# A change to a kernel

A Trainium2 kernel in Tile. Each change is traced through the code before it is run; then its result is given, and at the end why.

## The inputs

From the reference program:

~~~python
D_MODEL = 2048
BATCH = 1
SEQ = 256
DEPTH = 1
N_META = 16
BLOCK_Q = 128
ATT_HEAD_DIM = 64
ATT_V_DIM = 2 * ATT_HEAD_DIM
ATT_WIDTH = D_MODEL // 2
N_ATT_HEADS = ATT_WIDTH // ATT_V_DIM
CONV_WIDTH = D_MODEL // 2
CONV_K = 3
N_BRANCH = 2
QK_WIDTH = N_ATT_HEADS * 2 * ATT_HEAD_DIM
IN_WIDTH = 3 * QK_WIDTH + 3 * CONV_WIDTH
D_FF = ((8 * D_MODEL // 3 + 255) // 256) * 256
RMS_EPS = 1e-6
NEG_INF = -1e30
kernel_name = "hybrid_diffattn_shortconv_macaron"
_drawn_inputs = setup_inputs
def setup_inputs(seed: int = 0) -> dict:
    key = jax.random.key(seed)
    ks = jax.random.split(key, 24)
    D, F = D_MODEL, D_FF
    def nrm(k, shape, scale):
        return jax.random.normal(k, shape, jnp.float32) * scale
    def gain(k, shape):
        return 1.0 + 0.02 * jax.random.normal(k, shape, jnp.float32)
    return {
        "x": nrm(ks[0], (BATCH, SEQ, D), 1.0),
        "meta_tokens": nrm(ks[1], (N_META, D), 1.0),
        "norm_ffn1": gain(ks[2], (DEPTH, D)),
        "ffn1_w_gu": nrm(ks[3], (DEPTH, D, 2 * F), D ** -0.5),
        "ffn1_w_down": nrm(ks[4], (DEPTH, F, D), F ** -0.5),
        "norm_mix": gain(ks[5], (DEPTH, D)),
        "w_in": nrm(ks[6], (DEPTH, D, IN_WIDTH), D ** -0.5),
        "conv_w": nrm(ks[7], (DEPTH, CONV_K, CONV_WIDTH), CONV_K ** -0.5),
        "lambda_q1": nrm(ks[8], (DEPTH, ATT_HEAD_DIM), 0.1),
        "lambda_k1": nrm(ks[9], (DEPTH, ATT_HEAD_DIM), 0.1),
        "lambda_q2": nrm(ks[10], (DEPTH, ATT_HEAD_DIM), 0.1),
        "lambda_k2": nrm(ks[11], (DEPTH, ATT_HEAD_DIM), 0.1),
        "subln": gain(ks[12], (DEPTH, ATT_V_DIM)),
        "w_branch": nrm(ks[13], (DEPTH, N_BRANCH, ATT_WIDTH, D), ATT_WIDTH ** -0.5),
        "w_gate": nrm(ks[14], (DEPTH, D, N_BRANCH * D), D ** -0.5),
        "w_out": nrm(ks[15], (DEPTH, D, D), D ** -0.5),
        "norm_ffn2": gain(ks[16], (DEPTH, D)),
        "ffn2_w_gu": nrm(ks[17], (DEPTH, D, 2 * F), D ** -0.5),
        "ffn2_w_down": nrm(ks[18], (DEPTH, F, D), F ** -0.5),
        "norm_final": gain(ks[19], (D,)),
    }
def setup_inputs(seed=0):
    import zlib
    import numpy as np
    out = dict(_drawn_inputs(seed))
    spreads = {}
    factors = {'norm_ffn1': 5.104,
     'norm_mix': 2.727,
     'lambda_k1': 8.0,
     'lambda_q2': 8.0,
     'subln': 8.0,
     'norm_ffn2': 8.0,
     'norm_final': 2.911}
    for name, (base, spread) in spreads.items():
        noise = np.random.default_rng([zlib.crc32(name.encode()), seed]).standard_normal(out[name].shape)
        drawn = base * np.exp(spread * noise) if base else spread * noise
        out[name] = __import__('jax').numpy.asarray(drawn.astype(out[name].dtype))
    for name, factor in factors.items():
        out[name] = (out[name] * factor).astype(out[name].dtype)
    return out
~~~

## The kernel

This version passes the check below. Parts that the changes do not touch are left out, as marked.

~~~python
import math
from contextlib import ExitStack
import concourse.bass as bass
import concourse.tile as tile
from concourse import mybir
from concourse._compat import with_exitstack
from concourse.masks import make_identity
F32 = mybir.dt.float32
F32R = mybir.dt.float32r
AF = mybir.ActivationFunctionType
ALU = mybir.AluOpType
AX = mybir.AxisListType
P = 128
D = 2048
SEQ = 256
NMETA = 16
T = SEQ + NMETA
F = 5632
DC = D // P
GC = 4
GW = GC * P
W2 = D // 2
NH = 8
HD = 64
EPS = 1e-6
NEG = -1e30
LAM_INIT = 0.8 - 0.6 * math.exp(-0.3 * 0)
KB = 2
W_BUFS = 3
# ... lines 30 to 42 stand in the diff
SHORT = "DDDSDS"
STEP = 6
SQUARES = {2: (0, 1), 4: (2, 3), 6: (4, 5), 8: (6, 7, 8), 10: (9, 10, 11), 12: (12, 13), 14: (14, 15)}
@with_exitstack
def decoder_layer(ctx: ExitStack, tc: tile.TileContext, t, out):
    nc = tc.nc
    const = ctx.enter_context(tc.tile_pool(name="const", bufs=1))
    wpool = ctx.enter_context(tc.tile_pool(name="w", bufs=W_BUFS))
    apool = ctx.enter_context(tc.tile_pool(name="a", bufs=N_ACT))
    tmp = ctx.enter_context(tc.tile_pool(name="tmp", bufs=2))
    spill = ctx.enter_context(tc.tile_pool(name="spill", bufs=1, space=bass.MemoryType.DRAM))
    psum = ctx.enter_context(tc.tile_pool(name="ps", bufs=8, space=bass.MemoryType.PSUM))
    def bank(name):
        return psum.tile([P, 512], F32, tag="acc", name=name)
    def wide(shape, name):
        return tmp.tile(shape, F32, tag="wide", bufs=3, name=name)
    def raw_tile(name):
        return wpool.tile([P, 2, GW], F32, tag="st", bufs=ST_BUFS, name=name)
    def ev(shape, name):
        return tmp.tile(shape, F32, tag="ev", bufs=N_EV, name=name)
    class Chain:
        def __init__(self, engine):
            self.engine, self.last = engine, None
        def __getattr__(self, name):
            f = getattr(self.engine, name)
            def run(*a, **k):
                r = f(*a, **k)
                if self.last is not None:
                    tc.add_manual_dep(
                        r.ins,
                        self.last.name,
                        mybir.DependencyInfo(mybir.DependencyClass.NoSync, mybir.DependencyReason.DATA),
                        reason="chain",
                    )
                self.last = r.ins
                return r
            return run
    sync = Chain(nc.sync)
    ident = const.tile([P, P], F32, name="ident")
    make_identity(nc, ident)
    act1, pe = Chain(nc.scalar), Chain(nc.tensor)
# ... lines 84 to 90 stand in the diff
            sync.dma_start(out=xin[q][i][:, f0 - q * W2 : f1 - q * W2], in_=x[i * P : (i + 1) * P, f0:f1])
    def load_xm(f0, f1):
        q = f0 // W2
        act1.dma_start(out=xm[q][:, f0 - q * W2 : f1 - q * W2], in_=t["meta_tokens"][:, f0:f1])
    ones = const.tile([P, P], F32, name="ones")
    nc.vector.memset(ones, 1.0)
    idle = wide([P, WARM_COLS], "idle")
    nc.vector.memset(idle, 1.0)
    load_x(0, KB * P)
    load_xm(0, GW)
    act1.dma_start(out=grow, in_=t["norm_ffn1"][0].rearrange("(c p) -> c p", p=P))
    act1.mul(ones[:, 0:1], ones[:, 0:1], 1.0)
    load_xm(GW, W2)
    load_xm(W2, D)
    warm = bank("warm")
    gp = bank("gp")
    def keep_warm(n):
        pe.matmul(warm[:, :n], ident, idle[:, :n], start=True, stop=True)
    for _ in range(WARM):
# ... lines 110 to 120 stand in the diff
        sync.dma_start(
            out=vrows[G_CONV:G_SUB, :], in_=t["conv_w"][0].rearrange("k (c p) -> (k c) p", p=P)
        )
        sync.dma_start(out=vrows[G_SUB:NV, :], in_=t["subln"])
        for i, n in enumerate(("lambda_q1", "lambda_k1", "lambda_q2", "lambda_k2")):
            sync.dma_start(out=lamv[:, i, :], in_=t[n][0:1, :].to_broadcast([P, HD]))
    mask = const.tile([P, T], F32, name="mask")
    nc.vector.memset(mask, 0.0)
    nc.gpsimd.affine_select(
        out=mask[:, T - P :],
        in_=mask[:, T - P :],
        compare_op=ALU.is_ge,
        fill=NEG,
        base=0,
        pattern=[[-1, P]],
        channel_multiplier=1,
    )
    gain1 = const.tile([P, DC], F32, name="gain1")
    nc.vector.tensor_copy(gain1, gp[:, :DC])
    vec = const.tile([P, NV], F32, name="vec")
    def col(i):
        return vec[:, i : i + 1]
    lam = const.tile([P, 1], F32, name="lam")
    subg = const.tile([P, 1], F32, name="subg")
    def make_vec():
        vp = bank("vp")
# ... lines 147 to 153 stand in the diff
        lexp = const.tile([P, 2], F32, name="lexp")
        nc.scalar.activation(lexp, ldot, AF.Exp)
        nc.vector.tensor_sub(lam, lexp[:, 0:1], lexp[:, 1:2])
        nc.vector.tensor_scalar_add(lam, lam, LAM_INIT)
        nc.vector.tensor_scalar_mul(subg, col(G_SUB), 1.0 - LAM_INIT)
    sF = [apool.tile([P, GC, T], F32, tag="act", name=f"s{g}") for g in range(DC // GC)]
    def s(c, t0, t1=T):
        return sF[c // GC][:, c % GC, t0:t1]
    class Act:
        def __init__(self, name, chunks, width):
            self.width = width
            self.tiles = [
                apool.tile([P, 2, 2, width], F32R, tag="act", name=f"{name}{g}") for g in range(chunks // 2)
            ]
        def both(self, c, t0, t1):
            return self.tiles[c // 2][:, c % 2, :, t0:t1]
        def part(self, c, lo, t0, t1):
            return self.tiles[c // 2][:, c % 2, lo, t0:t1]
    def split(act, g, src):
        for k in range(2):
            tl, f = act.tiles[2 * g + k], src[:, 2 * k : 2 * k + 2, :]
            nc.scalar.copy(out=tl[:, :, 0, :], in_=f)
            nc.vector.tensor_sub(tl[:, :, 1, :], f, tl[:, :, 0, :].bitcast(F32))
    def gain_split(h, c, gain, act=nc.scalar, dve=nc.vector):
        w = h.width
        hi, lo = h.part(c, 0, 0, w), h.part(c, 1, 0, w)
        act.mul(hi, s(c, T - w), gain)
        dve.scalar_tensor_tensor(
            out=lo, in0=s(c, T - w), scalar=gain, in1=hi.bitcast(F32), op0=ALU.mult, op1=ALU.subtract
        )
    class Norm:
        def __init__(self, n0, name):
            self.n0, self.name, self.ssq, self.act, self.dve = n0, name, None, nc.scalar, nc.vector
        def add(self, c):
            first = self.ssq is None
            if first:
                self.ssq = tmp.tile([P, T], F32, tag="ssq", name="ssq")
            sq = self.ssq if first else tmp.tile([P, T], F32, tag="sq", name="sq")
            self.act.activation(sq[:, self.n0 :], s(c, self.n0), AF.Square)
            if not first:
                self.last = self.dve.tensor_add(self.ssq[:, self.n0 :], self.ssq[:, self.n0 :], sq[:, self.n0 :])
        def end(self):
# ... lines 196 to 202 stand in the diff
        def end_tok(self):
            ms = const.tile([P, 2], F32, name="tms" + self.name)
            for i in range(2):
                ps = bank("ssq_ps")
                nc.tensor.matmul(
                    ps[:, :1], self.ssq[:, NMETA + i * P : NMETA + (i + 1) * P], ones[:, 0:1], start=True, stop=True
                )
                nc.vector.tensor_scalar(ms[:, i : i + 1], ps[:, :1], 1.0 / D, EPS, op0=ALU.mult, op1=ALU.add)
# ... lines 211 to 217 stand in the diff
        nc.vector.tensor_mul(a, a, ms)
        nc.vector.tensor_scalar(a, a, -0.5, 1.5, op0=ALU.mult, op1=ALU.add)
        nc.vector.tensor_mul(out_, out_, a)
    class Store:
        def __init__(self):
            self.units, self.kept, self.count, self.v = [], {}, -DC // KB, None
        def want(self, w, r0, c0, c1):
            key = (w.tensor.name, r0, c0)
            self.kept[key] = [spill.tile([P, 2 * GW], F32, name=f"sums{len(self.kept)}{n}") for n in "ab"]
            self.units.append((w, r0, c0, c1, self.kept[key]))
        def get(self, w, r0, c0):
            return self.kept.get((w.tensor.name, r0, c0))
        def tick(self):
            n = self.count % STEP
            self.count += 1
            if self.count <= 0:
                return
            if n == 0 and self.units:
                w, r0, c0, c1, _ = self.units[0]
                self.v = [raw_tile(n) for n in ("ur", "un")]
                for tl, cq in zip(self.v, (c0, c1)):
                    nc.sync.dma_start(
                        out=tl, in_=w[r0 : r0 + 2 * P, cq : cq + GW].rearrange("(c p) f -> p c f", p=P)
                    )
            if n == STEP // 2 and self.v:
                kept = self.units.pop(0)[-1]
                (r, x), self.v = self.v, None
                ta, tb = raw_tile("ua"), raw_tile("ub")
                added(nc.vector, r, x, ta, tb)
                for tl, to in zip((ta, tb), kept):
                    nc.gpsimd.dma_start(out=to, in_=tl.rearrange("p c f -> p (c f)"))
    def added(v, r, x, ta, tb):
        v.tensor_add(ta[:, 0, :], r[:, 0, :], x[:, 0, :])
        v.tensor_add(ta[:, 1, :], x[:, 1, :], x[:, 0, :])
        v.tensor_add(tb[:, 0, :], ta[:, 0, :], x[:, 1, :])
        v.tensor_add(tb[:, 1, :], tb[:, 0, :], r[:, 1, :])
    store = Store()
    pending = []
    side = []
    def linear(act, chunks, w, k0, c0, t0, t1, name, evict, before=None, side_at=(5, 9, 13), evict_at=EVICT_AT):
        n = t1 - t0
        kb = KB
        acc = [bank(f"{name}_{j}") for j in range(GC)]
        for b in range(0, len(chunks), kb):
            blk = chunks[b : b + kb]
            r0 = (k0 + blk[0]) * P
            wh = wpool.tile([P, kb, GW], F32R, tag="wh", name="wh")
            wl = wpool.tile([P, kb, GW], F32R, tag="wl", name="wl")
            m = len(blk)
            sw = raw_tile("st")[:, :m, :]
            src = w[r0 : r0 + m * P, c0 : c0 + GW].rearrange("(c p) f -> p c f", p=P)
            if before is not None:
                before.block(blk, src, sw, wh, wl)
            else:
                nc.sync.dma_start(out=sw, in_=src)
                nc.scalar.copy(out=wh[:, :m, :], in_=sw)
                nc.vector.tensor_sub(wl[:, :m, :], sw, wh[:, :m, :].bitcast(F32))
                store.tick()
            for i, c in enumerate(blk):
                first, last = b + i == 0, b + i == len(chunks) - 1
                for j in range(GC):
                    a, f = acc[j][:, :n], slice(j * P, (j + 1) * P)
                    if 2 * n <= 512:
                        nc.tensor.matmul(acc[j][:, : 2 * n], wh[:, i, f], act.both(c, t0, t1), start=first, stop=False)
                        continue
                    nc.tensor.matmul(a, wh[:, i, f], act.part(c, 0, t0, t1), start=first, stop=False)
                    nc.tensor.matmul(a, wh[:, i, f], act.part(c, 1, t0, t1), start=False, stop=False)
                    nc.tensor.matmul(a, wl[:, i, f], act.part(c, 0, t0, t1), start=False, stop=last)
                if 2 * n <= 512 and i == len(blk) - 1:
                    for k, ck in enumerate(blk):
                        for j in range(GC):
                            nc.tensor.matmul(
                                acc[j][:, :n], wl[:, k, j * P : (j + 1) * P], act.part(ck, 0, t0, t1),
                                start=False, stop=last and k == i,
                            )
                if before is not None and b + i == 0:
                    before.between()
                if b + i == evict_at:
                    flush()
                if b + i in side_at and side:
# ... lines 298 to 300 left out
    def total(ps, n):
        if 2 * n > 512:
            return ps[:, :n]
        b = ev([P, SEQ], "half")
# ... lines 305 to 312 left out
    def gate_up(h, half, w_gu, norm, n0, before=None):
        n = T - n0
        m = Act("m", len(half) * GC, n)
        for gi, g in enumerate(half):
            sg = wide([P, GC, T], "sg")
            def gate(pg, sg=sg):
                rstd = norm.rstd[:, n0:]
                for j in range(GC):
                    gs = ev([P, 2, T], "gs")
# ... lines 322 to 330 left out
            linear(h, list(range(DC)), w_gu, 0, g * GW, 0, n, "pg", gate, before=before)
            before = None
            linear(h, list(range(DC)), w_gu, 0, F + g * GW, 0, n, "pu", up)
# ... lines 334 to 349 left out
    class Pairs:
        def __init__(self, name, kinds):
            self.kinds, self.tiles, self.f = kinds, [], {}
            for g, kind in enumerate(kinds):
                if kind == "D":
# ... lines 355 to 374 left out
        def gained(self, c, gain):
            g, k = c // 2, c % 2
            if self.kinds[g] == "D":
# ... lines 378 to 409 left out
        def __init__(self, prep, products, room, after=()):
# ... lines 411 to 414 left out
        wh = wpool.tile([P, 2, GW], F32R, tag="wh", name="wh")
        wl = wpool.tile([P, 2, GW], F32R, tag="wl", name="wl")
        return wh, wl
    def cast(wt, sw):
        nc.scalar.copy(out=wt[0][:, : sw.shape[1], :], in_=sw)
    def rest(wt, sw):
        m = sw.shape[1]
        dve.tensor_sub(wt[1][:, :m, :], sw, wt[0][:, :m, :].bitcast(F32))
    class Mixed:
        def __init__(self, act, pairs, w, k0, c0, c1, name, evict, steps=(), hold=0):
            self.act, self.w, self.k0, self.c0, self.c1, self.name = act, w, k0, c0, c1, name
            self.kinds = ["D" if hold else act.kinds[g] for g in pairs]
            self.banks, self.count = {}, {}
            for kind in self.kinds:
                for n in ("C11", "C12", "C21") + (("D22",) if kind == "D" else ("P1", "P5", "P6", "P7")):
                    self.count[n] = self.count.get(n, 0) + (6 if kind == "D" else 3)
            self.whole = dict(self.count)
            self.slots = []
            for n, g in enumerate(pairs):
                if self.kinds[n] == "D":
                    self.direct(g, n >= len(pairs) - hold)
                else:
                    self.mixed(g, n > 0 and self.kinds[n - 1] == "D")
# ... lines 438 to 453 left out
        def load(self, g, k):
            st = raw_tile("st")
            rows, c0, c1 = self.rows(g, k, 1), self.c0, self.c1
            if c1 == c0 + GW:
                nc.sync.dma_start(out=st.rearrange("p q f -> p (q f)"), in_=rows[:, 0, c0 : c0 + 2 * GW])
            else:
                for q, cq in enumerate((c0, c1)):
                    nc.sync.dma_start(out=st[:, q, :], in_=rows[:, 0, cq : cq + GW])
            return st
        def product(self, n, lhs, wh, wl, f0=0, f1=GW):
# ... lines 464 to 495 left out
        def mixed(self, g, after_direct):
# ... lines 497 to 499 left out
            kept = store.get(self.w, (self.k0 + 2 * g) * P, self.c0)
            def load():
                r, x = v["sr"], v["sx"] = raw_tile("sr"), raw_tile("sx")
                nc.sync.dma_start(out=r, in_=self.rows(g)[:, :, self.c0 : self.c0 + GW])
                if kept is None:
                    nc.sync.dma_start(out=x, in_=self.rows(g)[:, :, self.c1 : self.c1 + GW])
            def adds():
                r, x = v["sr"], v["sx"]
                ta = v["ta"] = raw_tile("ta")
                if kept is None:
# ... lines 510 to 513 left out
            def adds2():
                r, x, ta = v["sr"], v["sx"], v["ta"]
                tb = v["tb"] = raw_tile("tb")
                if kept is None:
# ... lines 518 to 522 left out
            early = kept is None and after_direct
# ... lines 524 to 573 left out
        slots = [x for l in linears for x in l.slots]
        for n in range(ahead):
            slots[n].prep()
        for n, slot in enumerate(slots):
# ... lines 578 to 590 left out
    class Plain:
        def __init__(self, act, w, c0, name, evict, steps=()):
            self.acc, self.slots = [], []
            st = {}
            def prep(b):
                sw = raw_tile("st")
                nc.sync.dma_start(
                    out=sw, in_=w[b * P : (b + 2) * P, c0 : c0 + GW].rearrange("(c p) f -> p c f", p=P)
# ... lines 599 to 602 left out
            def products(b):
# ... lines 604 to 611 left out
                for i, j, f in blocks:
                    nc.tensor.matmul(
                        self.acc[j][:, :SEQ], wl[:, i, f], act.part(b + i, 0, 0, SEQ),
                        start=False, stop=b + i == DC - 1,
                    )
            for b in range(0, DC, 2):
# ... lines 618 to 622 left out
    class Evict:
        def copies(self, B):
            self.q1, self.q5 = ev([P, GW], "q1"), ev([P, GW], "q5")
            nc.scalar.copy(out=self.q1, in_=B["P1"])
            nc.scalar.copy(out=self.q5, in_=B["P5"])
    class Parts:
# ... lines 629 to 641 left out
        def gained(self, c, gain):
            g, k = c // 2, c % 2
            if self.kinds[g] == "D":
# ... lines 645 to 652 left out
    class Gates(Evict):
        def __init__(self, to):
            self.to = to
        def soon(self, B):
            self.q5d, self.w = ev([P, GW], "q5d"), ev([P, GW], "w")
            dve.tensor_add(self.q5d, B["D22"], self.q5)
            dve.tensor_sub(self.w, B["P6"], self.q1)
        def late(self, B):
            q1, q5, q5d, w, to = self.q1, self.q5, self.q5d, self.w, self.to
            to.make()
            w2 = ev([P, GW], "w2")
# ... lines 664 to 683 left out
    class Branch:
        def __init__(self, gates, onto):
            self.gates, self.onto = gates, onto
        def late(self, B):
# ... lines 688 to 693 left out
            if self.onto is not None:
# ... lines 695 to 698 left out
    class Gated(Evict):
        def __init__(self, gi, norm, mt):
            self.gi, self.norm, self.mt = gi, norm, mt
        def soon(self, B):
            self.q5d, self.w = ev([P, GW], "q5d"), ev([P, GW], "w")
            dve.tensor_add(self.q5d, B["D22"], self.q5)
            dve.tensor_sub(self.w, B["P6"], self.q1)
        def late(self, B):
# ... lines 707 to 709 left out
            w2, g0, g1, u0 = [ev([P, GW], n) for n in ("w2", "g0", "g1", "u0")]
# ... lines 711 to 725 left out
    class Added(Evict):
# ... lines 727 to 731 left out
        def soon(self, B):
            self.w = ev([P, GW], "w")
            self.plus(1, 1, B["D22"])
            dve.tensor_sub(self.w, B["P6"], self.q1)
        def late(self, B):
            q1, q5, w = self.q1, self.q5, self.w
            w2 = ev([P, GW], "w2")
# ... lines 739 to 753 left out
    h1 = Act("h1", DC, T)
    norm1 = Norm(0, "1")
    class First:
        def __init__(self):
            self.act, self.dve = act1, Chain(nc.vector)
            self.pt = {}
            norm1.act, norm1.dve = self.act, self.dve
        def hi(self, c):
            self.act.mul(h1.part(c, 0, 0, T), self.pt[c][:, :T], gain1[:, c : c + 1])
        def lo(self, c):
            self.dve.scalar_tensor_tensor(
                out=h1.part(c, 1, 0, T), in0=self.pt[c][:, :T], scalar=gain1[:, c : c + 1],
                in1=h1.part(c, 0, 0, T).bitcast(F32), op0=ALU.mult, op1=ALU.subtract,
            )
        def kept(self, c):
            if c % 2 == 0:
                self.act.copy(out=s(c, 0), in_=self.pt[c][:, :T])
            else:
                self.dve.tensor_copy(s(c, 0), self.pt[c][:, :T])
        def turned(self, c):
            pt = bank("pt")
            q, cs = c // NH, slice(c % NH * P, (c % NH + 1) * P)
            pe.transpose(pt[:, :NMETA], xm[q][:, cs], ident[:NMETA, :NMETA])
            for i in range(2):
                pe.transpose(pt[:, NMETA + i * P : NMETA + (i + 1) * P], xin[q][i][:, cs], ident)
            self.pt[c] = pt
        def whole(self, cs, squares=()):
            for f in (self.hi, self.lo):
                for c in cs:
                    f(c)
            for c in cs[1:]:
                self.kept(c)
            for c in squares:
                norm1.add(c)
            for c in cs[:1]:
                self.kept(c)
        def begin(self, src, sw, wh, wl):
            for c in range(KB):
                sync.dma_start(out=sw[:, c, :], in_=src[:, c, :])
            load_x(KB * P, GW)
            for c in range(KB):
                self.turned(c)
                if c == 0:
                    keep_warm(P)
                self.hi(c)
                self.act.copy(out=wh[:, c, :], in_=sw[:, c, :])
                self.lo(c)
                self.dve.tensor_sub(wl[:, c, :], sw[:, c, :], wh[:, c, :].bitcast(F32))
            for c in range(KB):
                self.kept(c)
        def between(self):
            for c in (2, 3):
                self.turned(c)
            self.whole((2, 3))
        def block(self, blk, src, sw, wh, wl):
            c = blk[0]
            if c == 0:
                self.begin(src, sw, wh, wl)
                return
            sync.dma_start(out=sw, in_=src)
            if c in (2, 4, 6):
                load_x(c // 2 * GW, (c // 2 + 1) * GW)
            if c == 8:
                load_vectors()
            self.act.copy(out=wh, in_=sw)
            self.dve.tensor_sub(wl, sw, wh.bitcast(F32))
            new = [k for k in (c + 2, c + 3) if k < DC]
            for k in new:
                self.turned(k)
            self.whole(new, SQUARES[c])
            if c < DC - 2:
                return
            end = norm1.end
            pending.append(end)
            side.append(make_vec)
            def lam_step():
                with tc.issue_after(norm1.last.ins):
                    make_lam()
            side.append(lam_step)
    w_gu, w_down = t["ffn2_w_gu"][0], t["ffn2_w_down"][0]
    thirds = [list(range(0, 4)), list(range(4, 8)), list(range(8, ng))]
    def in_store(kinds, order):
        at = [g for g in order if kinds[g] == "S"]
        return [g for n, g in enumerate(at) if n or len(at) < 4]
    for third in thirds:
        whole = len(third) == GC
        for g in third:
            for k in in_store(HALF, range(8)):
                store.want(w_gu, 2 * k * P, g * GW, F + g * GW)
        kinds, order = (TURNED, ORDER) if whole else (SHORT, range(6))
        for u in range(2 if whole else 1):
            for k in in_store(kinds, order):
                store.want(w_down, (third[0] * GC + 2 * k) * P, u * W2, u * W2 + GW)
    before1 = First()
    h2 = Act("h2", DC, T)
    norm2 = Norm(0, "2")
    hg = Parts(h2, NMETA, MIXED, "hg")
    kept_s = [spill.tile([P, GC * T], F32, name=f"kept{g}") for g in range(DC // GC)]
    def after1(c):
        gain_split(h2, c, col(G_MIX + c))
        norm2.add(c)
        hg.gained(c, col(G_MIX + c))
        if c % GC == GC - 1:
            g = c // GC
            nc.gpsimd.dma_start(out=kept_s[g], in_=sF[g].rearrange("p c t -> p (c t)"))
        if c == DC - 1:
            side.append(norm2.end)
            side.append(norm2.end_tok)
    for half in halves:
        m = gate_up(h1, half, t["ffn1_w_gu"][0], norm1, 0, before1 if half is halves[0] else None)
        for c in range(0, DC, GC):
            def down(pd, c=c, final=half is halves[-1]):
                for j in range(GC):
                    nc.vector.scalar_tensor_tensor(
                        out=s(c + j, 0), in0=pd[j][:, :T], scalar=0.5, in1=s(c + j, 0), op0=ALU.mult, op1=ALU.add
                    )
                    if final:
                        after1(c + j)
            linear(m, list(range(len(half) * GC)), t["ffn1_w_down"][0], half[0] * GC, c * P, 0, T, "pd", down)
    w_in, w_gate, w_out = t["w_in"][0], t["w_gate"][0], t["w_out"][0]
    w_br = t["w_branch"][0]
    allk = list(range(DC))
    qT, kT = [None, None], [None, None]
    vA = apool.tile([NMETA, NH, P], F32, tag="act", name="vA")
    vN = [apool.tile([P, 2, GC, P], F32, tag="act", name=f"vN{g}") for g in range(2)]
    oN = [apool.tile([P, 2, GC, P], F32, tag="act", name=f"oN{g}") for g in range(2)]
    osq = const.tile([P, 2, NH], F32, name="osq")
    def qk_evict(dst, g, n0, nm):
        def f(ps):
            tl = apool.tile([P, GC, T - n0], F32, tag="act", name=f"{nm}T{g}")
            for j in range(GC):
                nc.vector.tensor_mul(tl[:, j, :], total(ps[j], T - n0), norm2.rstd[:, n0:])
            dst[g] = tl
        return f
    def v_evict(g):
        def f(ps):
            vt = wide([P, GC, T], "vt")
            for j in range(GC):
                nc.vector.tensor_mul(vt[:, j, :], ps[j][:, :T], norm2.rstd)
            steps = []
            def meta():
                pa = bank("pa")
                for j in range(GC):
                    nc.tensor.transpose(pa[:NMETA, j * P : (j + 1) * P], vt[:, j, :NMETA], ident)
                nc.vector.tensor_copy(vA[:, g * GC : (g + 1) * GC, :].rearrange("p c v -> p (c v)"), pa[:NMETA, :])
            def real(i):
                pv = bank("pv")
                for j in range(GC):
                    nc.tensor.transpose(pv[:, j * P : (j + 1) * P], vt[:, j, NMETA + i * P : NMETA + (i + 1) * P], ident)
                nc.scalar.copy(out=vN[g][:, i, :, :].rearrange("p c v -> p (c v)"), in_=pv)
            def all_():
                meta()
                real(0)
                real(1)
            side.insert(0, all_)
        return f
    class Unit:
        def __init__(self, h, qt):
            self.h, self.qt, self.g, self.j = h, qt, h // GC, h % GC
        def scores(self):
            qt, g, j = self.qt, self.g, self.j
            nk = NMETA + (qt + 1) * P
            sc = ev([P, 2, T], "sc")
            for c in range(2):
                rows = slice(c * HD, (c + 1) * HD)
                ps = bank("sc_ps")
                nc.tensor.matmul(
                    ps[:, :nk], qT[g][rows, j, qt * P : (qt + 1) * P], kT[g][rows, j, :nk], start=True, stop=True
                )
                nc.vector.scalar_tensor_tensor(
                    out=sc[:, c, :nk], in0=ps[:, :nk], scalar=HD**-0.5, in1=mask[:, T - nk :], op0=ALU.mult, op1=ALU.add
                )
            mx = tmp.tile([P, 2], F32, tag="mx", name="mx")
            nc.vector.tensor_reduce(out=mx, in_=sc[:, :, :nk], axis=AX.X, op=ALU.max, negate=True)
            sm = tmp.tile([P, 2], F32, tag="sm", name="sm")
            for c in range(2):
                nc.scalar.activation(
                    sc[:, c, :nk], sc[:, c, :nk], AF.Exp, bias=mx[:, c : c + 1], accum_out=sm[:, c : c + 1]
                )
            rs = tmp.tile([P, 2], F32, tag="rs", name="rs")
            nc.vector.reciprocal(rs, sm)
            nc.vector.tensor_mul(rs[:, 1:2], rs[:, 1:2], lam)
            nc.vector.tensor_scalar_mul(sc[:, 1, :nk], sc[:, 1, :nk], rs[:, 1:2])
            nc.vector.scalar_tensor_tensor(
                out=sc[:, 0, :nk], in0=sc[:, 0, :nk], scalar=rs[:, 0:1], in1=sc[:, 1, :nk], op0=ALU.mult, op1=ALU.subtract
            )
            self.sc = sc
        def turn(self):
            qt, sc = self.qt, self.sc
            pa = bank("aT")
            nc.tensor.transpose(pa[:NMETA, 2 * P : 3 * P], sc[:, 0, :NMETA], ident)
            for i in range(qt + 1):
                nc.tensor.transpose(pa[:, i * P : (i + 1) * P], sc[:, 0, NMETA + i * P : NMETA + (i + 1) * P], ident)
            ab = ev([P, 3, P], "ab")
            self.aA, self.aB = ab[:NMETA, 2, :], ab[:, :2, :]
            nc.scalar.copy(out=self.aA, in_=pa[:NMETA, 2 * P : 3 * P])
            nc.scalar.copy(
                out=self.aB[:, : qt + 1, :].rearrange("p i k -> p (i k)"), in_=pa[:, : (qt + 1) * P]
            )
        def values(self):
            h, qt, g, j = self.h, self.qt, self.g, self.j
            po = bank("po")
            nc.tensor.matmul(po[:, :P], self.aA, vA[:, h, :], start=True, stop=False)
# ... lines 957 to 963 stand in the diff
    def att_norm():
        oms = const.tile([P, 2 * NH], F32, name="oms")
        nc.vector.tensor_scalar(
            oms, osq.rearrange("p a b -> p (a b)"), 1.0 / P, EPS, op0=ALU.mult, op1=ALU.add
        )
        rsqrt(ors, oms, [P, 2 * NH], "o")
    yf = [None, None]
    def att_out(h):
        def f():
            g, j = h // GC, h % GC
            if j == 0:
                yf[g] = wide([P, GC, SEQ], "yf")
            pt = bank("yt")
            for qt in range(2):
                o = oN[g][:, qt, j, :]
                nc.vector.tensor_scalar_mul(o, o, ors[:, qt * NH + h : qt * NH + h + 1])
                nc.tensor.transpose(pt[:, qt * P : (qt + 1) * P], o, ident)
            nc.vector.tensor_scalar_mul(yf[g][:, j, :], pt[:, :SEQ], subg)
            if j == GC - 1:
                split(ya, g, yf[g])
        return f
    for g in range(2):
        linear(h2, allk, w_in, 0, W2 + g * GW, 0, T, "k", qk_evict(kT, g, 0, "k"))
        linear(h2, allk, w_in, 0, g * GW, NMETA, T, "q", qk_evict(qT, g, NMETA, "q"))
        linear(h2, allk, w_in, 0, 2 * W2 + g * GW, 0, T, "v", v_evict(g))
        if g == 0:
            units = [Unit(h, qt) for h in range(NH) for qt in range(2)]
            def att_step(i):
                def f():
                    if 0 <= i - 2 < len(units):
                        units[i - 2].values()
                    if 0 <= i - 1 < len(units):
                        units[i - 1].turn()
                    if i < len(units):
                        units[i].scores()
                return f
            side.extend(att_step(i) for i in range(len(units) + 2))
            side.append(att_norm)
            side.extend(att_out(h) for h in range(NH))
    n0 = NMETA - 2
    nu = T - n0
    yc = Act("yc", NH, SEQ)
    for g in range(2):
        cg = wide([P, GC, T], "cg")
        yv = apool.tile([P, GC, SEQ], F32, tag="act", name=f"yv{g}")
        def c_evict(ps, cg=cg):
            for j in range(GC):
                nc.vector.tensor_mul(cg[:, j, :nu], ps[j][:, :nu], norm2.rstd[:, n0:])
                nc.vector.tensor_mul(cg[:, j, :nu], cg[:, j, :nu], norm2.rstd[:, n0:])
        def u_evict(ps, cg=cg, yv=yv, g=g):
            for j in range(GC):
                nc.vector.tensor_mul(cg[:, j, :nu], ps[j][:, :nu], cg[:, j, :nu])
                taps = [col(G_CONV + k * NH + g * GC + j) for k in range(3)]
                nc.vector.tensor_scalar_mul(yv[:, j, :], cg[:, j, 0:SEQ], taps[0])
                for k in (1, 2):
                    nc.vector.scalar_tensor_tensor(
                        out=yv[:, j, :], in0=cg[:, j, k : k + SEQ], scalar=taps[k], in1=yv[:, j, :],
                        op0=ALU.mult, op1=ALU.add,
                    )
        def b_evict(ps, yv=yv, g=g):
            for j in range(GC):
                nc.vector.tensor_mul(yv[:, j, :], yv[:, j, :], norm2.rstd[:, NMETA:])
                nc.vector.tensor_mul(yv[:, j, :], total(ps[j], SEQ), yv[:, j, :])
            split(yc, g, yv)
        linear(h2, allk, w_in, 0, 4 * W2 + g * GW, n0, T, "c", c_evict)
        linear(h2, allk, w_in, 0, 5 * W2 + g * GW, n0, T, "u", u_evict)
        linear(h2, allk, w_in, 0, 3 * W2 + g * GW, NMETA, T, "b", b_evict)
    def side_step():
        if side:
            side.pop(0)()
    linears = []
    mg = Act("mg", DC, SEQ)
    def mg_back(g, v, k):
        pt = bank("mg_ps")
        q = k // 2
        for c in range(2):
            for i in range(2):
                nc.tensor.transpose(
                    pt[:, (2 * c + i) * P : (2 * c + i + 1) * P],
                    v.tiles[q][:, i, (2 * (k % 2) + c) * P : (2 * (k % 2) + c + 1) * P],
                    ident,
                )
        tl, f = mg.tiles[g], pt.rearrange("p (c t) -> p c t", c=2)
        nc.scalar.copy(out=tl[:, :, 0, :], in_=f)
        todo.insert(0, lambda: dve.tensor_sub(tl[:, :, 1, :], f, tl[:, :, 0, :].bitcast(F32)))
    def fetch_s():
        for g in range(DC // GC):
            sF[g] = apool.tile([P, GC, T], F32, tag="act", name=f"sb{g}")
            nc.gpsimd.dma_start(out=sF[g].rearrange("p c t -> p (c t)"), in_=kept_s[g])
    backs = []
    for dd in range(2):
        d0 = dd * W2
        g1, g0 = Values(True), Values(False)
        steps = list(zip((4, 4, 5, 5), backs))
        if dd == 0:
            steps = [(at, side_step) for at in (1, 1, 2, 2, 3, 3, 4, 4, 5, 5)]
        linears.append(Mixed(hg, range(DC // 2), w_gate, 0, D + d0, D + d0 + GW, "g", Gates(g1), steps))
        linears.append(
            Mixed(Parts(yc, 0, "DDDD"), range(4), w_br[1], 0, d0, d0 + GW, "z", Branch(g1, None))
        )
        linears.append(Mixed(hg, range(DC // 2), w_gate, 0, d0, d0 + GW, "g", Gates(g0)))
        linears.append(
            Mixed(
                Parts(ya, 0, "DDDD"), range(4), w_br[0], 0, d0, d0 + GW, "z", Branch(g0, g1),
                [(0, fetch_s)] if dd else (),
            )
        )
        backs = [lambda v=g1, k=k, dd=dd: mg_back(4 * dd + k, v, k) for k in range(4)]
    h3 = Pairs("h3", HALF)
    norm3 = Norm(NMETA, "3")
    sT = [[apool.tile([P, W2], F32, tag="act", name=f"sT{i}{q}") for q in range(2)] for i in range(2)]
    def turn(d, i):
        pt = bank("st_ps")
        for j in range(GC):
            nc.tensor.transpose(pt[:, j * P : (j + 1) * P], s(d * GC + j, NMETA + i * P, NMETA + (i + 1) * P), ident)
        nc.scalar.copy(out=sT[i][d // 2][:, d % 2 * GW : (d % 2 + 1) * GW], in_=pt)
    for d in range(D // GW):
        def o_evict(ps, d=d):
            for j in range(GC):
                c = d * GC + j
                for k in range(2):
                    nc.vector.tensor_add(s(c, NMETA), ps[j][:, k * SEQ : (k + 1) * SEQ], s(c, NMETA))
                h3.gained(c, col(G_FFN2 + c))
                norm3.add(c)
            if d == D // GW - 1:
                side.insert(0, norm3.end_tok)
            side.extend(lambda d=d, i=i: turn(d, i) for i in range(2))
        steps = [(at, side_step) for at in (3, 5, 6)]
        if d == 0:
            steps = [(0, drain), (1, backs[0]), (1, backs[1]), (1, drain), (2, backs[2]), (2, backs[3]), (2, drain)]
        linears.append(Plain(mg, w_out, d * GW, "o", o_evict, steps))
    gfin = [apool.tile([P, W2], F32, tag="act", name=f"gfin{q}") for q in range(2)]
    fss = const.tile([P, 2, 2 * 2], F32, name="fss")
    pre = const.tile([P, 2], F32, name="pre")
    froot = const.tile([P, 1], F32, name="froot")
    def begin(i):
        ssq = const.tile([P, 1], F32, name=f"fssq{i}")
        dve.tensor_reduce(out=ssq, in_=fss[:, i, :3], axis=AX.X, op=ALU.add)
        dve.tensor_scalar(pre[:, i : i + 1], ssq, 1.0 / D, EPS, op0=ALU.mult, op1=ALU.add)
    def root(i):
        fms, fr, a = [const.tile([P, 1], F32, name=f"{n}{i}") for n in ("fms", "fr", "fa")]
        dve.tensor_scalar(fms, fss[:, i, 3:4], 1.0 / D, pre[:, i : i + 1], op0=ALU.mult, op1=ALU.add)
        nc.scalar.activation(a, fms, AF.Sqrt)
        dve.reciprocal(fr, a)
        dve.scalar_tensor_tensor(out=a, in0=fr, scalar=fr, in1=fms, op0=ALU.mult, op1=ALU.mult)
        dve.tensor_scalar(a, a, -0.5, 1.5, op0=ALU.mult, op1=ALU.add)
        dve.tensor_mul(fr, fr, a)
        return fr
    def finish(i, parts, fr, act_parts):
        for k in (3, 0, 2, 1):
            y = parts[k]
            if k in act_parts:
                nc.scalar.mul(y, y, fr)
# ... lines 1117 to 1123 left out
    def load_gfin():
        for q in range(2):
            nc.gpsimd.dma_start(
                out=gfin[q],
                in_=t["norm_final"][q * W2 : (q + 1) * W2].rearrange("(o d) -> o d", o=1).to_broadcast([P, W2]),
            )
    for third in thirds:
        kinds, order = (TURNED, ORDER) if len(third) == GC else (SHORT, range(6))
        m = Pairs("m", kinds)
        for gi, g in enumerate(third):
            mt = {}
            steps = list(zip(LATER_AT, turns))
            if third is thirds[0] and gi == 0:
                steps += [(at, side_step) for at in range(2, 14)]
            linears.append(
                Mixed(h3, range(DC // 2), w_gu, 0, g * GW, F + g * GW, "pg", Gated(gi, norm3, mt), steps)
            )
            turns = [lambda m=m, gi=gi, mt=mt, k=k: m.turned(2 * gi + k, mt["mt"], k) for k in range(2)]
        final = third is thirds[-1]
        for u in range(2):
            def after(i, q, u=u, final=final):
# ... lines 1145 to 1152 left out
                y = ev([P, GW], "y") if u else v
# ... lines 1154 to 1185 left out
            linears.append(
                Mixed(
                    m, order, w_down, third[0] * GC, u * W2, u * W2 + GW, "pd",
# ... lines 1189 to 1193 left out
_INS = [
    "x", "meta_tokens", "norm_ffn1", "ffn1_w_gu", "ffn1_w_down", "norm_mix", "w_in", "conv_w", "lambda_q1",
    "lambda_k1", "lambda_q2", "lambda_k2", "subln", "w_branch", "w_gate", "w_out", "norm_ffn2", "ffn2_w_gu",
    "ffn2_w_down", "norm_final",
]
def kernel(**inputs):
# ... lines 1200 to 1204 left out
    for name in _INS:
        a = _np.ascontiguousarray(inputs[name])
        arrays[f"in_{name}_dram"] = a
        args[name] = nc.dram_tensor(f"in_{name}_dram", a.shape, mybir.dt.from_np(a.dtype), kind="ExternalInput").ap()
    out = nc.dram_tensor("out_dram", (1, SEQ, D), F32, kind="ExternalOutput").ap()
# ... lines 1210 to 1213 left out
~~~

## The check

Each version is built for the chip and then run in the instruction-level simulator with its race detector on. The run must end, and the outputs must be finite and agree with the reference within bounds. A version can fail by a data race, a semaphore race, a deadlock, NaN or inf, wrong values, a read of memory that it has not written, or a refusal by the build. The simulator fills memory that was never written with NaN and refuses most reads of bytes that still belong to an earlier tile. Tile gives a tile its slot at its first write; tiles of one tag take their slots in the order in which the code first writes them, while other ready work may be reordered; a deadlock over slots is found when the kernel is built. The race detector takes semaphore waits and drains, with what follows from them, as order. Queue order serves between TensorE's matmuls and transposes, except in the row-tile case below; on another engine it does not order a compute instruction's write after an earlier compute instruction's read, whatever the distance. It also counts as data races, when nothing orders them, two engines on one PSUM bank and 32-partition quadrant, reads included; two matmuls from different row tiles of one tiling mode into one bank and quadrant; and two Pool instructions in which different Q7 cores both read or both write the same 16 partitions, the cores being counted from each operand's start partition. A wait on an engine's compute instruction covers its earlier compute instructions. Most reads of SBUF or PSUM bytes last written under another tensor's name are refused, padding included.

## Change 1, to the kernel above

~~~diff
--- before.py
+++ after.py
@@ -30,13 +30,13 @@
 SCRATCH = 4096
 N_EV = 8
 ST_BUFS = 8
-N_ACT = 28
+N_ACT = 29
 EVICT_AT = 1
 WARM = 3
 WARM_COLS = 256
 HOLD = 3
 LATER_AT = (4, 5)
-MIXED = "DDDSDSDS"
+MIXED = "DSDSDSDS"
 HALF = "DDDDSSSS"
 TURNED = "DSDSDSDS"
 ORDER = (0, 2, 4, 6, 1, 3, 5, 7)
@@ -84,7 +84,7 @@
     x = t["x"][0]
     xm = [apool.tile([NMETA, W2], F32, tag="act", name=f"xm{q}") for q in range(2)]
     xin = [[apool.tile([P, W2], F32, tag="act", name=f"xin{q}{i}") for i in range(2)] for q in range(2)]
-    grow = const.tile([DC, P], F32, name="grow")
+    grow = ev([DC, P], "grow")
     def load_x(f0, f1):
         q = f0 // W2
         for i in range(2):
@@ -110,11 +110,11 @@
         keep_warm(WARM_COLS)
     pe.transpose(gp[:, :DC], grow, ident[:DC, :DC])
     NV = 2 * DC + 3 * NH + 1
-    vrows = const.tile([NV, P], F32, name="vrows")
+    vrows = ev([NV, P], "vrows")
     G_MIX, G_FFN2, G_CONV, G_SUB = 0, DC, 2 * DC, NV - 1
     def load_gain(g0, src):
         sync.dma_start(out=vrows[g0 : g0 + DC, :], in_=src.rearrange("(c p) -> c p", p=P))
-    lamv = const.tile([P, 4, HD], F32, name="lamv")
+    lamv = ev([P, 4, HD], "lamv")
     def load_vectors():
         load_gain(G_MIX, t["norm_mix"][0])
         load_gain(G_FFN2, t["norm_ffn2"][0])
@@ -147,7 +147,7 @@
         nc.tensor.transpose(vp[:, :NV], vrows, ident[:NV, :NV])
         nc.vector.tensor_copy(vec, vp[:, :NV])
     def make_lam():
-        lprod = tmp.tile([P, 2, HD], F32, tag="lprod", bufs=1, name="lprod")
+        lprod = ev([P, 2, HD], "lprod")
         nc.vector.tensor_mul(lprod, lamv[:, 0:4:2, :], lamv[:, 1:4:2, :])
         ldot = const.tile([P, 2], F32, name="ldot")
         nc.vector.tensor_reduce(out=ldot, in_=lprod, axis=AX.X, op=ALU.add)
@@ -196,7 +196,7 @@
             n0 = self.n0
             ps = bank("ssq_ps")
             nc.tensor.matmul(ps[:, n0:T], ones, self.ssq[:, n0:], start=True, stop=True)
-            ms = tmp.tile([P, T], F32, tag="ms", bufs=1, name="ms")
+            ms = ev([P, T], "ms")
             nc.vector.tensor_scalar(ms[:, n0:], ps[:, n0:T], 1.0 / D, EPS, op0=ALU.mult, op1=ALU.add)
             self.rstd = tmp.tile([P, T], F32, tag="rstd", name="rstd")
             rsqrt(self.rstd[:, n0:], ms[:, n0:], [P, T - n0], self.name)
@@ -211,7 +211,7 @@
             self.rtok = const.tile([P, 2], F32, name="rtok" + self.name)
             rsqrt(self.rtok, ms, [P, 2], "t" + self.name)
     def rsqrt(out_, ms, shape, name):
-        a = tmp.tile([P, T], F32, tag="rsa", bufs=1, name="rsa" + name)[:, : shape[1]]
+        a = ev([P, T], "rsa" + name)[:, : shape[1]]
         nc.scalar.activation(a, ms, AF.Sqrt)
         nc.vector.reciprocal(out_, a)
         nc.vector.tensor_mul(a, out_, out_)
@@ -957,7 +957,7 @@
             for i in range(qt + 1):
                 nc.tensor.matmul(po[:, :P], self.aB[:, i, :], vN[g][:, i, j, :], start=False, stop=i == qt)
             nc.vector.tensor_copy(oN[g][:, qt, j, :], po[:, :P])
-            junk = tmp.tile([P, P], F32, tag="junk", bufs=1, name="junk")
+            junk = ev([P, P], "junk")
             nc.scalar.activation(junk, oN[g][:, qt, j, :], AF.Square, accum_out=osq[:, qt, h : h + 1])
     ya = Act("ya", NH, SEQ)
     ors = const.tile([P, 2 * NH], F32, name="ors")
~~~

### Trace

1. The hunks, in order:
- `N_ACT` goes from 28 to 29: one more "act" slot of GC*T*4 = 4352 B.
- `MIXED` goes from "DDDSDSDS" to "DSDSDSDS": pair 1 of `hg` turns from D to S. This touches `Parts(h2, NMETA, MIXED, "hg")` and the four `Mixed(hg, ...)` linears.
- `grow`, `vrows` and `lamv` move from `const` to tag "ev" (8 slots).
- `lprod`, `ms`, `rsa` and `junk` move from one-slot tags to "ev".

2. Space. The largest printed "ev" tile is [P, 2, T], 2176 B. The moved tiles are 512 B (`grow`, `vrows`, `lprod`, `junk`), 1024 B (`lamv`) and 1088 B (`ms`, `rsa`), so the slot does not grow. Removed: 4*512 + 1024 + 2*1088 = 5248 B. Added: 4352 B. SBUF use falls by 896 B, and the build has no new space problem from these lines.

3. Can `grow` be read before it is written under its own name? `act1.dma_start(out=grow, ...)` writes all 16 rows, and `pe.transpose(gp[:, :DC], grow, ident[:DC, :DC])` reads exactly those. `ev` is defined above its first call. This closes. `vrows` is filled by two `load_gain` calls (rows 0-15, 16-31), the conv rows 32-55 and row 56. The transpose reads NV = 57 rows, all written. `lamv` gets its four rows by broadcast.

4. Do long-lived "ev" tiles starve the tag? `vrows` and `lamv` are first written at c == 8 of the first linear. `make_vec` and `lam_step` join `side` at c == 14, after position 13 has passed, so they run at positions 5 and 9 of the next linear. Until then two slots are held. `norm1.end` takes `ms` and `rsa`, making four. `gate` makes a `gs` per j, and its printed result home is `sg`, a "wide" tile. Nothing printed in `make_vec` needs a slot of this tag, so `vrows` can always be released. `lprod` comes after that release. No cycle follows.

5. Attention steps: `values` releases an `ab` and writes `junk`, `turn` writes an `ab`, `scores` writes a `sc`. At most two `sc`, two `ab` and one `junk` are alive, plus short "half" tiles: below eight. `junk` is written by ACT and read by nothing. The `rsa` tile is written by `nc.scalar.activation(a, ms, AF.Sqrt)` over its slice before any DVE read. Tile supplies the waits for each reuse. These moves close.

6. `MIXED` and "act" room. `h2` has 8 tiles. One more S pair needs its combined operands; the `Parts` body is left out, so the exact number of tiles cannot be formed. One added slot would match one tile per S pair. `store.want` uses `HALF`, `TURNED` and `SHORT`, not `MIXED`, so stored sums do not change.

7. `MIXED` and PSUM. `Mixed.__init__` counts banks: a D pair uses C11, C12, C21, D22; an S pair uses C11, C12, C21, P1, P5, P6, P7. A mixed linear therefore ends with C11, C12, C21, D22, P1, P5, P6, P7 = 8 full [P, 512] banks, and the PSUM pool has `bufs=8`. The Trainium skill's PSUM page gives 8 banks per partition, so none is left once the first S pair has opened its four. They stay open until their last product and eviction at the end of the linear.

8. Who else needs a bank in that linear? For dd = 1 the first gate linear gets `steps = list(zip((4, 4, 5, 5), backs))`, and each back runs `mg_back`, whose first line is `pt = bank("mg_ps")`. Are 4 and 5 slots or pairs? `steps += [(at, side_step) for at in range(2, 14)]` goes past 8 pairs, so the index counts slots. `load(self, g, k)` takes a half of a D pair, which points to two slots per D pair. The slot bodies are left out.

9. By hand, old order: D pairs 0, 1, 2 fill slots 0 to 5. At slots 4 and 5 four banks are open, and `mg_ps` takes a fifth and more. The first S begins at slot 6, after the last back. The preceding z linear is "DDDD", with four banks, evicted early. It fits.

10. By hand, new order: D pair 0 fills slots 0 and 1, and the S pair begins at slot 2. By slot 4 C11, C12, C21, D22, P1, P5, P6, P7 are very likely all open. `mg_back` then asks for a ninth bank. It can only come from this linear's own eviction.

11. Could the scheduler let the transposes drift until after that eviction? The transposes use `nc.tensor` and no chain, and later products open no bank, so on PE alone they could. But `mg_back` also queues `todo.insert(0, lambda: dve.tensor_sub(tl[:, :, 1, :], f, ...))`, where f is the `mg_ps` bank. `rest` uses the same object: `dve.tensor_sub(wt[1][:, :m, :], sw, ...)`. If `dve` is a `Chain` like `act1` (its definition is left out), each of its instructions is held behind the one before. Later `wl` tiles then stand behind the `mg_ps` subtraction, that waits for the transposes, those for a bank, the bank for the last product, and the last product for a later `wl`. That is a closed ring over slots.

12. Could side steps in the dd = 0 linear meet the same? About 29 items face 27 side positions, so a few `att_out` calls remain for steps (1, 1, 2, ...). `bank("yt")` there falls near the first S slot. It is tighter than before, but secondary.

13. Weighing. The "ev" moves and the space close. The riskiest element is the S pair moved to slot 2 while steps at slots 4 and 5 still ask for a bank, with nothing in the diff moving those steps. The ring depends on left-out slot bodies and on `dve` being chained, both strongly suggested. The forecast is that the build finds a slot deadlock on the PSUM tag; should those lines free banks otherwise, the version passes.

Verdict before the run: it deadlocks (chance of passing: 35 in 100).

### Result

The version deadlocked.

~~~text
DeadlockException: Deadlock detected!
Tile mg_ps_14179 (needed by I-14180, InstMatmult from kernel.py::1041) is waiting for a slot of tag 'acc' of pool 'ps' (bufs=8); all of that tag's slots are held by gC11_14103, gC12_14107, gC21_14111, gD22_14115, gP1_14140, gP5_14151, gP6_14172, gP7_14155.
Tile wh_14273 (needed by I-14275, InstTensorCopy from kernel.py::419) is waiting for a slot of tag 'wh' (without tag= or offset=, a tile's tag is its name) of pool 'w' (bufs=3); all of that tag's slots are held by wh_14219, wh_14236, wh_14261.
If the tiles on a line above must be live at the same time, raise bufs= for their tag or give some of them another tag.
  line 1210, in kernel: with tile.TileContext(nc) as tc:
~~~

## Trying a fix

Steps 9 to 11 found this fault: `mg_ps_14179` is the ninth bank beside the eight held, `gC11_14103` through `gP7_14155`, and `wh_14273`, blocked by three older `wh` tiles, is the weight side of that ring. The backs must ask before slot 2 opens the P banks.

~~~diff
--- before.py
+++ after.py
@@ -1055,5 +1055,5 @@
         d0 = dd * W2
         g1, g0 = Values(True), Values(False)
-        steps = list(zip((4, 4, 5, 5), backs))
+        steps = [(0, drain)] + [(1, f) for f in (*backs[:2], drain, *backs[2:], drain)]
         if dd == 0:
             steps = [(at, side_step) for at in (1, 1, 2, 2, 3, 3, 4, 4, 5, 5)]
~~~

Once the z banks are evicted, only C11, C12, C21 and D22 are open at slots 0 and 1, so four banks remain for `mg_ps`. The `drain` at slot 0 likely issues the last z eviction first, as the first `Plain` linear does after the same kind of linear; later drains issue the bank-reading subtractions. `MIXED` stays. The main risk is left-out slot and queue order: an eviction queued too late, or P banks opened before slot 2. Passing is more likely than not. Chance of passing: 77 in 100.

The patched version passed the check.

The run confirms that moving the steps to slots 0 and 1, with the three `drain` calls, lets the build finish and the values agree; the patched version was not run on a chip. It cures the fault and keeps both `MIXED` and the moves to "ev". It gives up the backs' later place at slots 4 and 5, and the drains put queued work earlier. No run tested the drains apart from the move. That they issue the z eviction and the bank-reading subtractions rests on left-out lines.

## Why change 1 failed

A linear with both kinds of pair ends up holding eight accumulators, and the `acc` tag has `bufs=8`. A step that asks this tag for another bank therefore has to come before the first S pair has opened its four, or wait for the linear's own eviction. The count comes from the bank lists in `Mixed.__init__` and from `bufs=8`. Here the wait could not end: the message shows `mg_ps_14179` waiting for one of the eight banks while `wh_14273`, a later weight tile, waits for three that are held. What ties the two waits, likely the order on `dve` of step 11, lies in left-out lines.

Before the change, three leading D pairs protected the steps: likely at two slots each, they kept the P banks closed through slots 4 and 5.

On a chip. The build stops while the instructions are being ordered, so no program exists and nothing reaches a chip.

The trace in hindsight. The forecast was right. Steps 7 to 10 decided it: eight accumulators, an unmoved step at slots 4 and 5, and the first S pair moved from slot 6 to slot 2.

Steps 8, 10 and 11 rested on left-out slot bodies, and step 11 also on a guess that `dve` is chained. The message shows `wh` as the starved weight tag and does not confirm the `dve` link. The patched version passes with the backs before slot 2, which agrees with the S pair placed at slot 2 but does not show its slots directly.

The tighter place of `bank("yt")` in step 12 was not reported. The patch leaves the dd = 0 steps alone, and the patched version passed with them.

To carry over. When a change reorders pair kinds in a linear that accumulates into all eight PSUM banks, find the slot at which the last accumulators open. Compare it with every interleaved step that still asks the same tag for a bank.
